# Splitting the first RMS norm's cross-partition sum ("mix0") into high and low F32R matmuls, and reordering the PE work around it

A Trainium2 kernel in raw Bass, reviewed for correctness before it was run.

## The reference

~~~python
import functools
import jax, jax.numpy as jnp
from jax import lax
import numpy as np
D_MODEL = 1024
BATCH = 1
SEQ = 256
DEPTH = 2
DEC_BATCH = 8
DEC_SEQ = 1
PAST_LEN = 1024
PAGE_SIZE = 128
N_A_LAYERS = DEPTH // 2
N_B_LAYERS = DEPTH - N_A_LAYERS
CHUNK = 128
D_SGU = 2 * D_MODEL
SGU_GROUPS = 8
SGU_GROUP_DIM = D_SGU // SGU_GROUPS
N_HEADS = 16
QK_NOPE_DIM = 128
QK_ROPE_DIM = 64
V_HEAD_DIM = 128
Q_LORA_RANK = 384
KV_LORA_RANK = 256
ROPE_THETA = 10000.0
D_FF = -(-8 * D_MODEL // (3 * 256)) * 256
ATTN_SCALE = (QK_NOPE_DIM + QK_ROPE_DIM) ** -0.5
EPS = 1e-6
Q_BLOCK = 128
kernel_name = "yoco_chunk_sgu_mla_decoder_step"
def rmsnorm(x, g):
    xf = x.astype(jnp.float32)
    y = xf * lax.rsqrt(jnp.mean(xf * xf, axis=-1, keepdims=True) + EPS)
    return (y * g.astype(jnp.float32)).astype(x.dtype)
def rope(x, pos):
    inv = ROPE_THETA ** (-jnp.arange(0, QK_ROPE_DIM, 2, dtype=jnp.float32) / QK_ROPE_DIM)
    ang = pos[:, None] * inv[None, :]
    ang = ang.reshape((ang.shape[0],) + (1,) * (x.ndim - 3) + (ang.shape[1],))
    cos, sin = jnp.cos(ang), jnp.sin(ang)
    x1, x2 = jnp.split(x.astype(jnp.float32), 2, axis=-1)
    return jnp.concatenate([x1 * cos - x2 * sin, x2 * cos + x1 * sin], axis=-1).astype(x.dtype)
def swiglu(h, w_in, w_out):
    g, u = jnp.split(h @ w_in, 2, axis=-1)
    return (jax.nn.silu(g) * u) @ w_out
def chunk_sgu(h, w_in, v_norm, w_s, b_s, w_out):
    z = jax.nn.gelu(h @ w_in)
    u, v = jnp.split(z, 2, axis=-1)
    v = rmsnorm(v, v_norm)
    B, L, _ = v.shape
    Lp = -(-L // CHUNK) * CHUNK
    vp = jnp.pad(v, ((0, 0), (0, Lp - L), (0, 0)))
    vc = vp.reshape(B, Lp // CHUNK, CHUNK, SGU_GROUPS, SGU_GROUP_DIM)
    ws = w_s * jnp.tril(jnp.ones((CHUNK, CHUNK), dtype=w_s.dtype))
    mixed = jnp.einsum('gts,bcsgd->bctgd', ws, vc) + jnp.transpose(b_s)[:, :, None]
    mixed = mixed.reshape(B, Lp, D_SGU)[:, :L]
    return (u * mixed) @ w_out, v
def shared_kv(h, norm_g, w_dkv, lat_norm, pos):
    ckr = rmsnorm(h, norm_g) @ w_dkv
    c = rmsnorm(ckr[..., :KV_LORA_RANK], lat_norm)
    kr = rope(ckr[..., KV_LORA_RANK:], pos)
    return c, kr
def mla_query(hn, w_dq, q_norm, w_uq, w_uk, pos):
    B, L, _ = hn.shape
    cq = rmsnorm(hn @ w_dq, q_norm)
    q = (cq @ w_uq).reshape(B, L, N_HEADS, QK_NOPE_DIM + QK_ROPE_DIM)
    q_nope, q_rope = q[..., :QK_NOPE_DIM], q[..., QK_NOPE_DIM:]
    q_rope = rope(q_rope, pos)
    q_lat = jnp.einsum('blhd,chd->blhc', q_nope, w_uk)
    return q_lat, q_rope
def attend_prompt(q_lat, q_rope, c, kr):
    B, L = q_lat.shape[:2]
    qb = min(Q_BLOCK, L)
    nb = L // qb
    ql = q_lat.reshape(B, nb, qb, N_HEADS, KV_LORA_RANK).transpose(1, 0, 2, 3, 4)
    qr = q_rope.reshape(B, nb, qb, N_HEADS, QK_ROPE_DIM).transpose(1, 0, 2, 3, 4)
    kpos = jnp.arange(L)
    def block(args):
        i, qlb, qrb = args
        s = (jnp.einsum('bqhc,bkc->bhqk', qlb, c, preferred_element_type=jnp.float32)
             + jnp.einsum('bqhr,bkr->bhqk', qrb, kr, preferred_element_type=jnp.float32)) * ATTN_SCALE
        qpos = i * qb + jnp.arange(qb)
        s = jnp.where(kpos[None, :] <= qpos[:, None], s, -jnp.inf)
        p = jax.nn.softmax(s, axis=-1).astype(c.dtype)
        return jnp.einsum('bhqk,bkc->bqhc', p, c)
    o = lax.map(block, (jnp.arange(nb), ql, qr))
    return o.transpose(1, 0, 2, 3, 4).reshape(B, L, N_HEADS, KV_LORA_RANK)
def attend_sample(q_lat, q_rope, c_new, kr_new, c_past, kr_past):
    s_past = (jnp.einsum('bqhc,bkc->bhqk', q_lat, c_past, preferred_element_type=jnp.float32)
              + jnp.einsum('bqhr,bkr->bhqk', q_rope, kr_past, preferred_element_type=jnp.float32))
    s_new = (jnp.einsum('bqhc,bkc->bhqk', q_lat, c_new, preferred_element_type=jnp.float32)
             + jnp.einsum('bqhr,bkr->bhqk', q_rope, kr_new, preferred_element_type=jnp.float32))
    n = c_new.shape[1]
    s_new = jnp.where(jnp.tril(jnp.ones((n, n), dtype=bool)), s_new, -jnp.inf)
    s = jnp.concatenate([s_past, s_new], axis=-1) * ATTN_SCALE
    p = jax.nn.softmax(s, axis=-1).astype(c_new.dtype)
    P = c_past.shape[1]
    return (jnp.einsum('bhqk,bkc->bqhc', p[..., :P], c_past)
            + jnp.einsum('bhqk,bkc->bqhc', p[..., P:], c_new))
def trunk(x, pos, attend, norm_mix, sgu_w_in, sgu_v_norm, sgu_w_s, sgu_b_s, sgu_w_out,
          norm_ffn, ffn_w_in, ffn_w_out, kv_norm, w_dkv, kv_latent_norm, w_uk, w_uv,
          w_dq, q_norm, w_uq, w_o, final_norm):
    h = x
    v_rows = []
    c = kr = None
    for l in range(DEPTH):
        hn = rmsnorm(h, norm_mix[l])
        if l < N_A_LAYERS:
            a_out, v = chunk_sgu(hn, sgu_w_in[l], sgu_v_norm[l], sgu_w_s[l], sgu_b_s[l], sgu_w_out[l])
            h = h + a_out
            v_rows.append(v)
        else:
            j = l - N_A_LAYERS
            q_lat, q_rope = mla_query(hn, w_dq[j], q_norm[j], w_uq[j], w_uk, pos)
            o_lat = attend(q_lat, q_rope, c, kr)
            o = jnp.einsum('blhc,chv->blhv', o_lat, w_uv)
            h = h + o.reshape(o.shape[0], o.shape[1], N_HEADS * V_HEAD_DIM) @ w_o[j]
        h = h + swiglu(rmsnorm(h, norm_ffn[l]), ffn_w_in[l], ffn_w_out[l])
        if l == N_A_LAYERS - 1:
            c, kr = shared_kv(h, kv_norm, w_dkv, kv_latent_norm, pos)
    return rmsnorm(h, final_norm), c, kr, jnp.stack(v_rows)
def setup_inputs(seed: int = 0) -> dict:
    key = jax.random.key(seed)
    ks = jax.random.split(key, 26)
    f32 = jnp.float32
    def w(k, shape, fan_in):
        return jax.random.normal(k, shape, f32) * fan_in ** -0.5
    def gain(k, shape):
        return 1.0 + 0.05 * jax.random.normal(k, shape, f32)
    n_pages = PAST_LEN // PAGE_SIZE
    n_used = DEC_BATCH * n_pages
    n_phys = n_used + max(1, n_used // 4)
    perm = jax.random.permutation(ks[3], n_phys)[:n_used]
    page_table = perm.reshape(DEC_BATCH, n_pages).astype(jnp.int32)
    return {
        "x_prompt": jax.random.normal(ks[0], (BATCH, SEQ, D_MODEL), f32),
        "x_sample": jax.random.normal(ks[1], (DEC_BATCH, DEC_SEQ, D_MODEL), f32),
        "cache_kv_latent": jax.random.normal(ks[2], (n_phys, PAGE_SIZE, KV_LORA_RANK), f32),
        "cache_k_rope": jax.random.normal(ks[4], (n_phys, PAGE_SIZE, QK_ROPE_DIM), f32),
        "page_table": page_table,
        "norm_mix": gain(ks[5], (DEPTH, D_MODEL)),
        "sgu_w_in": w(ks[6], (N_A_LAYERS, D_MODEL, 2 * D_SGU), D_MODEL),
        "sgu_v_norm": gain(ks[7], (N_A_LAYERS, D_SGU)),
        "sgu_w_s": 0.5 * w(ks[8], (N_A_LAYERS, SGU_GROUPS, CHUNK, CHUNK), CHUNK),
        "sgu_b_s": 1.0 + 0.1 * jax.random.normal(ks[9], (N_A_LAYERS, SGU_GROUPS, CHUNK), f32),
        "sgu_w_out": w(ks[10], (N_A_LAYERS, D_SGU, D_MODEL), D_SGU),
        "norm_ffn": gain(ks[11], (DEPTH, D_MODEL)),
        "ffn_w_in": w(ks[12], (DEPTH, D_MODEL, 2 * D_FF), D_MODEL),
        "ffn_w_out": w(ks[13], (DEPTH, D_FF, D_MODEL), D_FF),
        "kv_norm": gain(ks[14], (D_MODEL,)),
        "w_dkv": w(ks[15], (D_MODEL, KV_LORA_RANK + QK_ROPE_DIM), D_MODEL),
        "kv_latent_norm": gain(ks[16], (KV_LORA_RANK,)),
        "w_uk": w(ks[17], (KV_LORA_RANK, N_HEADS, QK_NOPE_DIM), KV_LORA_RANK),
        "w_uv": w(ks[18], (KV_LORA_RANK, N_HEADS, V_HEAD_DIM), KV_LORA_RANK),
        "w_dq": w(ks[19], (N_B_LAYERS, D_MODEL, Q_LORA_RANK), D_MODEL),
        "q_norm": gain(ks[20], (N_B_LAYERS, Q_LORA_RANK)),
        "w_uq": w(ks[21], (N_B_LAYERS, Q_LORA_RANK, N_HEADS * (QK_NOPE_DIM + QK_ROPE_DIM)), Q_LORA_RANK),
        "w_o": w(ks[22], (N_B_LAYERS, N_HEADS * V_HEAD_DIM, D_MODEL), N_HEADS * V_HEAD_DIM),
        "final_norm": gain(ks[23], (D_MODEL,)),
    }
def reference(x_prompt, x_sample, cache_kv_latent, cache_k_rope, page_table,
              norm_mix, sgu_w_in, sgu_v_norm, sgu_w_s, sgu_b_s, sgu_w_out,
              norm_ffn, ffn_w_in, ffn_w_out, kv_norm, w_dkv, kv_latent_norm, w_uk, w_uv,
              w_dq, q_norm, w_uq, w_o, final_norm):
    params = (norm_mix, sgu_w_in, sgu_v_norm, sgu_w_s, sgu_b_s, sgu_w_out,
              norm_ffn, ffn_w_in, ffn_w_out, kv_norm, w_dkv, kv_latent_norm, w_uk, w_uv,
              w_dq, q_norm, w_uq, w_o, final_norm)
    pos_p = jnp.arange(x_prompt.shape[1], dtype=jnp.float32)
    y_prompt, kv_latent_prompt, k_rope_prompt, _ = trunk(x_prompt, pos_p, attend_prompt, *params)
    n_seq, n_pages = page_table.shape
    c_past = cache_kv_latent[page_table].reshape(n_seq, n_pages * PAGE_SIZE, KV_LORA_RANK)
    kr_past = cache_k_rope[page_table].reshape(n_seq, n_pages * PAGE_SIZE, QK_ROPE_DIM)
    pos_s = jnp.arange(x_sample.shape[1], dtype=jnp.float32) + PAST_LEN
    attend_s = functools.partial(attend_sample, c_past=c_past, kr_past=kr_past)
    y_sample, kv_latent_sample, k_rope_sample, sgu_v_sample = trunk(x_sample, pos_s, attend_s, *params)
    return (y_prompt, y_sample, kv_latent_prompt, k_rope_prompt, kv_latent_sample, k_rope_sample, sgu_v_sample)
_drawn_inputs = setup_inputs
def setup_inputs(seed=0):
    import zlib
    import numpy as np
    out = dict(_drawn_inputs(seed))
    spreads = {}
    factors = {'q_norm': 8.0}
    for name, (base, spread) in spreads.items():
        noise = np.random.default_rng([zlib.crc32(name.encode()), seed]).standard_normal(out[name].shape)
        drawn = base * np.exp(spread * noise) if base else spread * noise
        out[name] = __import__('jax').numpy.asarray(drawn.astype(out[name].dtype))
    for name, factor in factors.items():
        out[name] = (out[name] * factor).astype(out[name].dtype)
    return out
~~~

## The kernel before

This version passed the check below.

Parts that the change does not touch are left out, as marked.

~~~python
from contextlib import ExitStack
import numpy as np
import concourse.bass as bass
from concourse import mybir
F32 = mybir.dt.float32
F32R = mybir.dt.float32r
I32 = mybir.dt.int32
ACT = mybir.ActivationFunctionType
ALU = mybir.AluOpType
AX = mybir.AxisListType.X
P = 128
D = 1024
NP_, NS = 256, 8
T = NP_ + NS
KD = D // P
DS = 2048
KS = DS // P
GROUPS = 8
FF = 2816
KF = FF // P
H = 16
PAIRS = H // 2
LAT, ROPE, NOPE = 256, 64, 128
KL = LAT // P
QR = 384
KQ = QR // P
PAGES, PHYS = 8, 80
KEYT = LAT + ROPE
PAGE = KEYT + LAT
BUFS = 3
SCALE = float((NOPE + ROPE) ** -0.5)
EPS = 1e-6
NEG = -3.0e38
PAST = 1024
THETA = 10000.0
BLK = 8
SLAB = BLK * P
RING = 4
AHEAD = 3
BANKS = 4
FO = 3
X2_AT = 24736
STAGES = {}
# ... lines 44 to 50 left out
SLABS = _s
NORMS = [("mix0", D, KD), ("v", DS, KS), ("ffn0", D, KD), ("mix1", D, KD), ("q", QR, KQ), ("lat", LAT, KL),
         ("ffn1", D, KD), ("final", D, KD)]
NQ = {name: q for q, (name, _, _) in enumerate(NORMS)}
ACC0 = [sum(n for _, _, n in NORMS[:q]) for q in range(len(NORMS))]
SQ0 = [sum(n for _, _, n in NORMS[:q]) for q in range(len(NORMS))]
STEPS = 2
WARM = 9
# ... lines 59 to 64 left out
def build(nc, xT, w_stream, w_uv, gains, v_gain, lat_gain, q_gain, wsT, ws00_in, bs, cosT, sinT, w_ukT, pages, table,
          y_out, c_out, kr_out, v_out):
    with ExitStack() as ctx:
        def sb(name, shape, dt=F32, c=ctx):
            return c.enter_context(nc.sbuf_tensor(name, shape, dt))
        def sem(name):
            return ctx.enter_context(nc.semaphore(name))
        ps = ctx.enter_context(nc.psum_tensor("ps", [P, 8, 512], F32))
# ... lines 73 to 93 left out
        G = {"mix0": 0, "mix1": 1, "ffn0": 2, "ffn1": 3, "kv": 4, "final": 5}
# ... lines 95 to 100 left out
        rsh = sb("rsh", [P, 2, 2])
        rih = sb("rih", [P, 2, 2])
        nms = sb("nms", [P, NS])
        rss = sb("rss", [P, NS])
        with ExitStack() as a:
            v = sb("v", [P, 4, T], c=a)
            vsr = sb("vsr", [P, KS, NS], c=a)
            wsraw = sb("wsraw", [P, GROUPS, P], c=a)
            wsboth = sb("wsboth", [P, 2, GROUPS, 2, P], F32R, a)
            bsb = sb("bsb", [P, GROUPS, P], c=a)
            ws00 = sb("ws00", [P, GROUPS, 1], c=a)
            vs = sb("vs", [P, KS, NS], c=a)
            mbs = sb("mbs", [P, KS, NS], c=a)
            yv = sb("yv", [P, NS + 2], c=a)
            Rv = sb("Rv", [P, NS + 2], c=a)
            vthi = sb("vthi", [P, KS, 2, P], F32R, a)
            vtlo = sb("vtlo", [P, KS, 2, P], F32R, a)
            u = sb("u", [P, 4, T], c=a)
            ghi = sb("ghi", [P, KS, T], F32R, a)
            glo = sb("glo", [P, KS, T], F32R, a)
        with ExitStack() as f:
            ahi = sb("ahi", [P, KF, T], F32R, f)
            alo = sb("alo", [P, KF, T], F32R, f)
            f_end = sb("f_end", [P, 1], c=f)
        with ExitStack() as g:
            x2_gap = sb("x2_gap", [P, X2_AT], c=g)
            x2hi = sb("x2hi", [P, KD, T], F32R, g)
            x2lo = sb("x2lo", [P, KD, T], F32R, g)
        ohi = sb("ohi", [P, H, T], F32R)
        olo = sb("olo", [P, H, T], F32R)
        qrb = sb("qrb", [P, H, NP_], F32R)
        cT = sb("cT", [P, KL, T])
        kr = sb("kr", [P, T])
        cThi = sb("cThi", [P, KL, NP_], F32R)
        cTlo = sb("cTlo", [P, KL, NP_], F32R)
        krboth = sb("krboth", [P, 2, NP_], F32R)
        pg = sb("pg", [P, BUFS, PAGES, PAGE])
        qsl = sb("qsl", [P, KL, NS, H])
        qsr = sb("qsr", [P, 2, NS, H])
        qns = sb("qns", [P, H, NS])
        krhi, krlo = krboth[:, 0], krboth[:, 1]
        swap = work[:, 6, 0:P]
        total_hi = sb("total_hi", [P, T], F32R)
        total_lo = sb("total_lo", [P, T], F32R)
        SPLIT_SUMS = ("ffn0", "mix1", "q", "ffn1")
        halves = lambda x: x.rearrange("p (a k) -> p a k", a=2)
        flat_hi, flat_lo = (x[:].rearrange("p a b -> p (a b)") for x in (xhi, xlo))
        cqhi, cqlo = (x[:, 0:3 * T].rearrange("p (a b) -> p a b", a=3) for x in (flat_hi, flat_lo))
        kboth = flat_hi[:, 0:4 * NP_].rearrange("p (l a k) -> p l a k", l=2, a=2)
        khi, klo = kboth[:, 0], kboth[:, 1]
        vhi, vlo = (halves(flat_lo[:, x * 2 * NP_:(x + 1) * 2 * NP_]) for x in range(2))
        pthi, ptlo = (halves(x[:, 4 * NP_:4 * NP_ + 6 * P]) for x in (flat_hi, flat_lo))
        half = [slice(z * T // 2, (z + 1) * T // 2) for z in range(2)]
        SUM_BANKS = (4, 7)
        PIECES = ((0, 0, 2), (0, 2, 5), (0, 5, 8), (1, 0, 3), (1, 3, 6), (1, 6, 8))
        result = raw[:].rearrange("p r k -> p (r k)")[:, 0:KD * T].rearrange("p (z k t) -> p z k t", z=2, k=KD)
        acc = ps[:, 5, 0:T]
        Rq = tt[:, 2, :]
        pr = tt[:].rearrange("p a t -> p (a t)")[:, 0:6 * P].rearrange("p (e k) -> p e k", e=2)
        ps_ = sq[:].rearrange("p a t -> p (a t)")[:, 0:2 * P]
        pT = sq[:].rearrange("p a t -> p (a t)")[:, 2 * P:4 * P].rearrange("p (b k) -> p b k", b=2)
        flat = work[:].rearrange("p a t -> p (a t)")
        os_ = flat[:, 0:NS * LAT].rearrange("p (s c) -> p s c", s=NS)
        qlt = flat[:, 0:4 * LAT].rearrange("p (a c) -> p a c", a=4)
        qrs = flat[:, 7 * T:7 * T + PAIRS * NS].rearrange("p (a s) -> p a s", a=PAIRS)
        last_pages = pg[:, BUFS - 1].rearrange("p g k -> p (g k)")
        ukT = last_pages[:, 0:H * LAT].rearrange("p (h c) -> p h c", h=H)
        uvraw = last_pages[:, 0:H * LAT].rearrange("p (h v) -> p h v", v=P)
        scratch = pg[:, 0].rearrange("p g k -> p (g k)")
        taken = [0]
        def room(p, n):
            taken[0] += n
            return scratch[0:p, taken[0] - n:taken[0]]
        by_strip = lambda x: x.rearrange("p (j h) -> p j h", j=5)
        dd, ww = by_strip(room(NS, 5 * H)), by_strip(room(NS, 5 * H))
        lw = room(NS, 4 * H).rearrange("p (j h) -> p j h", j=4)
        ll, mn, wn = (room(NS, H) for _ in range(3))
        l4, rr, nsn = (ps[0:NS, 5, 3 * P + 64 + x * H:3 * P + 64 + (x + 1) * H] for x in range(3))
        wt = room(NS, P).rearrange("p (j h) -> p j h", j=4)
        wnd = room(NS, NS * H).rearrange("p (s h) -> p s h", s=NS)
        nst = room(NS, NS * H).rearrange("p (s h) -> p s h", s=NS)
        cNs = room(NS, LAT)
        selw = room(P, NS * H).rearrange("p (s h) -> p s h", s=NS)
        ols = room(P, KL * H * NS).rearrange("p (c h s) -> p c h s", c=KL, h=H)
        ov = room(P, 4 * P)
        olt = room(P, 2 * LAT)
        raw_ready = [sem(f"raw_ready{r}") for r in range(RING)]
        raw_first, raw_second, hi_first, lo_first = map(sem, ("raw_first", "raw_second", "hi_first", "lo_first"))
        h_in = [sem(f"h_in{q}") for q in range(KD // 2)]
# ... lines 190 to 195 left out
        psum_read = sem("psum_read")
        sq_done, acc_done, sum_done, root_done, norm_step, rms_ready = map(
            sem, ("sq_done", "acc_done", "sum_done", "root_done", "norm_step", "rms_ready"))
        total_hi_done, total_lo_done = map(sem, ("total_hi_done", "total_lo_done"))
        xhi_done, xlo_done = map(sem, ("xhi_done", "xlo_done"))
# ... lines 201 to 232 left out
        EARLY, EARLY_BANK, TWICE = 4, 7, 10
        LATER = 11
        X0 = {"mix0": 0, "ffn0": KD, "mix1": 2 * KD, "ffn1": 4 * KD}
        QA_S, QA_N = STAGES["qa"]
        PR_S = STAGES["pr"][0]
        WO_S = STAGES["wo"][0]
        MID = (0, 2, 3, 4, 6, 7, None, None)
        END = (1, None, None, 5, None, None, None, None)
        JOIN = 5
        CATCH = (6, 10)
        ahead_of = lambda u_: None if u_ - 1 in CATCH else 3 - sum(u_ > c for c in CATCH)
        FIRST_WO, WO_BANK = 8, 7
# ... lines 245 to 251 left out
        def turned_bank(p):
            return ps[:, 5 if p % 2 else 3, 0:T]
        def key_views(bank):
            return ps[:, bank, :].rearrange("p (b k) -> p b k", b=2)
        block = ctx.enter_context(nc.Block())
        @block.sync
# ... lines 258 to 371 left out
            pool.dma_start(v_out, vs[:]).then_inc(v_saved, 16)
            splits(STAGES["so"][0] + AHEAD, STAGES["dq"][0] + AHEAD)
            splits(STAGES["dq"][0] + AHEAD, PR_S)
            pool.wait_ge(ct_done, 1)
            pool.dma_start(c_out, cT[:]).then_inc(ckr_saved, 16)
            kr_ready(pool)
            pool.dma_start(kr_out, kr[0:ROPE, :]).then_inc(ckr_saved, 16)
            splits(PR_S, SLABS)
            pool.wait_ge(v_saved, 16)
            pool.wait_ge(ckr_saved, 32)
        @block.scalar
        def _(act):
            def split(c, i=0, k=0):
                if isinstance(i, int) and c + k * i >= SLABS:
                    return
                wait(act, raw_ready[c % RING], 16 * (c // RING + 1), i, 16 * k // RING)
                wait(act, slab_used, c - RING + 1, i, k)
                act.activation(whi[:, c % RING, :], raw[:, c % RING, :], ACT.Copy).then_inc(hi_ready, 1)
            def square(q, m, src, i=0, k=0):
                wait(act, acc_done, ACC0[q] + (max(m - 1, 0) if isinstance(i, int) else m - 1), i, k)
                act.activation(sq[:, m % 2, :], src, ACT.Square).then_inc(sq_done, 1)
            tables = iter(range(2 * len(NORMS) + 1))
            def table(function):
                at = next(tables)
                act.activation(idle[:, at:at + 1], one[:], function)
            def root(name, then=None):
                q = NQ[name]
                act.wait_ge(sum_done, q + 1)
                wait(act, rms_ready, q)
                act.activation(yr[:], ps[:, 4, 0:T], ACT.Abs_reciprocal_sqrt, bias=eps[:, 0:1],
                               scale=1.0 / NORMS[q][1]).then_inc(root_done, 1)
                if then:
                    table(then)
            def prepare(name, m, i=0, k=0):
                at = i * k + m if k else m
                square(NQ[name], m, h[:, at, :], i, k)
                if name != "final":
                    gained(name, at, m == KD - 1)
                else:
                    act.wait_ge(sq_done, SQ0[NQ[name]] + m + 1)
                    act.activation(h[:, at, :], h[:, at, :], ACT.Copy, scale=gn[:, G[name], at, :]).then_inc(hg_done, 1)
            def total_high(name):
                q = NQ[name]
                act.wait_ge(acc_done, ACC0[q] + NORMS[q][2])
                act.wait_ge(sum_done, q)
                act.activation(total_hi[:], acc, ACT.Copy).then_inc(total_hi_done, 1)
            def gained(name, at, last=False):
                act.activation(xhi[:, at, :], h[:, at, :], ACT.Copy,
                               scale=gn[:, G[name], at, :]).then_inc(xhi_done, 1)
                if last:
                    total_high(name)
                if name == "mix1":
                    act.activation(x2hi[:, at, :], h[:, at, :], ACT.Copy,
                                   scale=gn[:, G["kv"], at, :]).then_inc(xhi_done, 1)
            act.dma_start(gn[:].rearrange("p g k o -> p (g k o)"), gains).then_inc(gains_in, 16)
            act.wait_ge(const_done, 4)
            table(ACT.Abs_reciprocal_sqrt)
            act.wait_ge(gains_in, 16)
            def first_high(m):
                act.wait_ge(h_in[m // 2], 16)
                gained("mix0", m)
            def first_split(c, half, ready, done):
                act.wait_ge(ready, 16)
                w = slice(half * SLAB // 2, (half + 1) * SLAB // 2)
                act.activation(whi[:, c, w], raw[:, c, w], ACT.Copy).then_inc(done, 1)
            first_split(0, 0, raw_first, hi_first)
            for m in range(KD // 2):
                first_high(m)
            first_split(1, 0, raw_second, hi_first)
            first_split(0, 1, raw_ready[0], hi_ready)
            for m in range(KD // 2, KD):
                first_high(m)
            first_split(1, 1, raw_ready[1], hi_ready)
            for m in range(KD):
                act.wait_ge(h_in[m // 2], 16)
                square(NQ["mix0"], m, h[:, m, :])
                if m in (1, 5):
                    split(2 + m // 4)
            split(AHEAD + 1)
            split(AHEAD + 2)
            root("mix0")
            table(ACT.Gelu_apprx_tanh)
            def vt_hi(u_, i):
                wait(act, vt_done, u_ + 1, i, 4)
                act.activation(vthi[:, i * 4 + u_].rearrange("p a b -> p (a b)"), ps[:, 6 + u_ % 2, 0:NP_],
                               ACT.Copy).then_inc(vthi_done, 1)
            def v_chunk(u_, i):
                if not isinstance(i, int) or u_ > 1:
                    split(u_ + AHEAD + 1, i, 4)
                wait(act, psum_read, u_ + 1, i, 4)
                wait(act, vt_done, u_ - 3, i, 4)
                act.activation(v[:, u_ % 4, :], tt[:, u_ % 2, :], ACT.Gelu_apprx_tanh).then_inc(gelu_done, 1)
                wait(act, gelu_done, u_ + 1, i, 4)
                act.activation(vsr[:, i * 4 + u_, :], v[:, u_ % 4, NP_:T], ACT.Copy).then_inc(vsr_done, 1)
                square(NQ["v"], u_, v[:, u_ % 4, :], i, 4)
                if not isinstance(i, int) or u_ > 1:
                    vt_hi(u_ - 2, i)
            for u_ in range(4):
                v_chunk(u_, 0)
            with act.Fori(1, KS // 4) as i:
                for u_ in range(4):
                    v_chunk(u_, i)
            for u_ in range(KS - 2, KS):
                vt_hi(u_, 0)
            def gelu_u(u_, i):
                wait(act, psum_read, KS + u_ + 1, i, 4)
                wait(act, gt_done, u_ - 3, i, 4)
                act.activation(u[:, u_ % 4, :], tt[:, u_ % 2, :], ACT.Gelu_apprx_tanh).then_inc(gelu_done, 1)
            gelu_u(0, 0)
            q = NQ["v"]
            table(ACT.Abs_reciprocal_sqrt)
            act.wait_ge(sum_done, q + 1)
            act.activation(yv[:], ps[:, 4, 0:NS + 2], ACT.Abs_reciprocal_sqrt, bias=eps[:, 0:1], scale=1.0 / DS).then_inc(root_done, 1)
            split(KS + 1 + AHEAD)
            def mixing_high(half):
                for c in range(2):
                    act.activation(wsboth[:, c, 4 * half:4 * half + 4, 0], wsraw[:, 4 * half:4 * half + 4], ACT.Copy,
                                   scale=Rv[:, NS + c:NS + c + 1]).then_inc(wshi_done, 1)
            act.wait_ge(wsm_done, 1)
            act.wait_ge(rms_ready, q + 1)
            mixing_high(0)
            table(ACT.Gelu_apprx_tanh)
            gelu_u(1, 0)
            split(KS + 2 + AHEAD)
# ... lines 496 to 533 left out
            def ffn_in(layer):
# ... lines 535 to 552 left out
                with act.Fori(1, KF // 2) as i:
                    for w in range(2):
                        pair(w, i)
            residual("so", "ffn0", 2)
            ffn_in(0)
            residual("fo0", "mix1", FO)
            s0, n0 = STAGES["dq"]
            root("mix1")
            for d in range(KQ):
                split(s0 + d + AHEAD)
                act.wait_ge(cqr_done, d + 1)
                square(NQ["q"], d, ps[:, d, 0:T])
            total_high("q")
            s0, n0 = STAGES["kv"]
            split(s0 + AHEAD)
# ... lines 568 to 653 left out
            for p in range(PAIRS):
# ... lines 655 to 668 left out
                if p == JOIN + 1:
                    act.wait_ge(ol_done, 1)
                    act.activation(olt, ps[:, 7, :], ACT.Copy).then_inc(olc_done, 1)
                turned_high(p, 0)
                if MID[p] is not None:
                    sample_exponentials(MID[p])
                turned_high(p, 1)
                if p < PAIRS - 1:
                    keys_high(p + 1)
                if MID[p] is not None:
                    sample_turned(MID[p])
                split(PR_S + p + AHEAD)
                heads_high(p)
                if p == JOIN:
                    act.wait_ge(dd_done, 2)
                    act.activation(ww, dd, ACT.Exp).then_inc(ww_done, 1)
                if MID[p] is not None:
                    sample_out(MID[p])
                if END[p] is not None:
                    sample_exponentials(END[p])
            residual("wo", "ffn1", 2)
            ffn_in(1)
            residual("fo1", "final", FO)
        @block.vector
        def _(dve):
            def lo_of(out, full, hi):
                return dve.tensor_tensor(out, full, hi.bitcast(F32), ALU.subtract)
            def add_square(q, m, i=0, k=0):
                if q == NQ["final"] and m == KD - 1:
                    return
                wait(dve, sq_done, SQ0[q] + m + 1, i, k)
                if isinstance(i, int) and m == 0:
                    dve.tensor_copy(acc, sq[:, 0, :]).then_inc(acc_done, 1)
                    return
                wait(dve, acc_done, ACC0[q] + m, i, k)
                last = isinstance(i, int) and m == NORMS[q][2] - (2 if q == NQ["final"] else 1)
                if last:
                    wait(dve, sum_done, q)
                whole = last and not any(q == NQ[name] for name in SPLIT_SUMS)
                dve.tensor_tensor(total[:] if whole else acc, acc, sq[:, m % 2, :], ALU.add).then_inc(acc_done, 1)
            def total_low(name):
                q = NQ[name]
                dve.wait_ge(acc_done, ACC0[q] + NORMS[q][2])
                dve.wait_ge(total_hi_done, SPLIT_SUMS.index(name) + 1)
                dve.wait_ge(sum_done, q)
                lo_of(total_lo[:], acc, total_hi[:]).then_inc(total_lo_done, 1)
            def inverse_root(name, R):
                refined(NQ[name], ps[:, 4, 0:T], yr[:], R[:])
            def refined(q, square, y, R):
                dve.wait_ge(root_done, q + 1)
                n = NORMS[q][1]
                dve.scalar_tensor_tensor(out=square, in0=square, scalar=n * EPS, in1=y, op0=ALU.add,
                                         op1=ALU.mult).then_inc(norm_step, 1)
                dve.wait_ge(norm_step, STEPS * q + 1)
                dve.scalar_tensor_tensor(out=square, in0=square, scalar=-0.5 / n, in1=y, op0=ALU.mult,
                                         op1=ALU.mult).then_inc(norm_step, 1)
                dve.wait_ge(norm_step, STEPS * q + 2)
                dve.scalar_tensor_tensor(out=R, in0=square, scalar=1.5, in1=y, op0=ALU.add,
                                         op1=ALU.mult).then_inc(rms_ready, 1)
                dve.wait_ge(rms_ready, q + 1)
            def scaled(out, n, R, i=0, k=0, src=None):
                return dve.tensor_tensor(out, ps[:, n, 0:T], R[:], ALU.mult).then_inc(psum_read, 1)
            def prepare(name, m, i=0, k=0):
                at = i * k + m if k else m
                add_square(NQ[name], m, i, k)
                if name != "final":
                    gained(name, m, at, i, k)
            def gained(name, m, at, i=0, k=0):
                per = 2 if name == "mix1" else 1
                for z, (gain, hi, lo) in enumerate(((name, xhi, xlo), ("kv", x2hi, x2lo))[:per]):
                    wait(dve, xhi_done, X0[name] + per * m + z + 1, i, per * k)
                    dve.scalar_tensor_tensor(out=lo[:, at, :], in0=h[:, at, :], scalar=gn[:, G[gain], at, :],
                                             in1=hi[:, at, :].bitcast(F32), op0=ALU.mult,
                                             op1=ALU.subtract).then_inc(xlo_done, 1)
                    if z == 0 and m == KD - 1 and name in SPLIT_SUMS:
                        total_low(name)
            dve.memset(ps[:, 5:8, T:512], 0.0).then_inc(zero_done, 1)
            dve.wait_ge(gains_in, 16)
            def first_slab_low(c, half, ready, done):
                dve.wait_ge(ready, c + 1)
                w = slice(half * SLAB // 2, (half + 1) * SLAB // 2)
                lo_of(wlo[:, c, w], raw[:, c, w], whi[:, c, w]).then_inc(done, 1)
            for m in range(KD // 2):
                gained("mix0", m, m)
            first_slab_low(0, 0, hi_first, lo_first)
            first_slab_low(1, 0, hi_first, lo_first)
            for m in range(KD // 2, KD):
                gained("mix0", m, m)
            first_slab_low(0, 1, hi_ready, lo_ready)
            first_slab_low(1, 1, hi_ready, lo_ready)
            for m in range(KD):
                add_square(NQ["mix0"], m)
            inverse_root("mix0", Ra)
            def vt_lo(u_, i):
                at = i * 4 + u_
                wait(dve, vthi_done, u_ + 1, i, 4)
                lo_of(vtlo[:, at].rearrange("p a b -> p (a b)"), ps[:, 6 + u_ % 2, 0:NP_],
                      vthi[:, at].rearrange("p a b -> p (a b)")).then_inc(vtlo_done, 1)
            def scaled_v(u_, i):
                wait(dve, slab_used, u_ + 1, i, 4)
                wait(dve, gelu_done, u_ - 1, i, 4)
                scaled(tt[:, u_ % 2, :], EARLY_BANK if isinstance(i, int) and u_ == EARLY else u_ % BANKS, Ra)
            def v_chunk(u_, i):
                if not isinstance(i, int) or u_ != EARLY:
                    scaled_v(u_, i)
                if not isinstance(i, int) or u_ > 0:
                    add_square(NQ["v"], u_ - 1, i, 4)
                if isinstance(i, int) and u_ == EARLY - 1:
                    scaled_v(EARLY, i)
                if not isinstance(i, int) or u_ > 1:
                    vt_lo(u_ - 2, i)
            for u_ in range(8):
                v_chunk(u_, 0)
            with dve.Fori(2, KS // 4) as i:
                for u_ in range(4):
                    v_chunk(u_, i)
            add_square(NQ["v"], KS - 1)
            def scaled_u(u_, i):
                wait(dve, slab_used, KS + u_ + 1, i, 4)
                wait(dve, gelu_done, KS + u_ - 1, i, 4)
                scaled(tt[:, u_ % 2, :], u_ % BANKS, Ra)
            scaled_u(0, 0)
            for u_ in range(KS - 2, KS):
                vt_lo(u_, 0)
            refined(NQ["v"], ps[:, 4, 0:NS + 2], yv[:], Rv[:])
            scaled_u(1, 0)
            def mixing_low(half):
                g = slice(4 * half, 4 * half + 4)
                for c in range(2):
                    dve.wait_ge(wshi_done, 2 * half + c + 1)
                    dve.scalar_tensor_tensor(out=wsboth[:, c, g, 1], in0=wsraw[:, g], scalar=Rv[:, NS + c:NS + c + 1],
                                             in1=wsboth[:, c, g, 0].bitcast(F32), op0=ALU.mult,
                                             op1=ALU.subtract).then_inc(wslo_done, 1)
            mixing_low(0)
            dve.wait_ge(sgu_in, 64)
            dve.wait_ge(vsr_done, KS)
            dve.tensor_tensor(vs[:], vsr[:], Rv[:, 0:NS].unsqueeze(1).broadcast_to([P, KS, NS]),
# ... lines 806 to 817 left out
            def parts_added(u_, i):
                at = i * 4 + u_
                bank = 4 + u_ % 4
                wait(dve, mix_done, u_ + 1, i, 4)
                mixed, below = (ps[:, bank, x * NP_:(x + 1) * NP_].rearrange("p (a t) -> p a t", a=2) for x in range(2))
                low = sq[:, u_ % 2, 0:NP_].rearrange("p (a t) -> p a t", a=2)
                dve.scalar_tensor_tensor(out=low, in0=below, scalar=gv[:, at, :],
# ... lines 825 to 829 left out
                wait(dve, mixr_done, u_ + 1, i, 4)
                dve.tensor_copy(ps[:, bank, NP_:T], mbs[:, at, :]).then_inc(mbc_done, 1)
            def gate(u_, i):
                bank = 4 + u_ % 4
                wait(dve, mbc_done, u_ + 1, i, 4)
                wait(dve, mixr_done, u_ + 1, i, 4)
                wait(dve, gelu_done, KS + u_ + 1, i, 4)
                dve.tensor_tensor(ps[:, bank, 0:T], ps[:, bank, 0:T], u[:, u_ % 4, :], ALU.mult).then_inc(gt_done, 1)
            def gated_low(u_, i):
                at = i * 4 + u_
# ... lines 840 to 854 left out
            def residual(stage, name, per):
                s0, n0 = STAGES[stage]
                def chunk(m, i, k):
                    at = i * k + m if k else m
                    wait(dve, slab_used, s0 + per * (m + 1), i, per * k)
                    bank = WO_BANK if stage == "wo" and m == 0 else (n0 + m) % BANKS
                    if name == "final" and m == KD - 1:
                        for z in range(2):
                            dve.tensor_tensor(h[:, at, half[z]], ps[:, bank, half[z]], h[:, at, half[z]],
                                              ALU.add).then_inc(hl_done, 1)
                        return
                    dve.tensor_tensor(h[:, at, :], ps[:, bank, 0:T], h[:, at, :],
                                      ALU.add).then_inc(psum_read, 1)
                    prepare(name, m, i, k)
                for m in range(KD):
                    chunk(m, 0, 0)
            def ffn_in(layer):
# ... lines 872 to 892 left out
                with dve.Fori(1, KF // 2) as i:
                    for w in range(2):
                        pair(w, i)
            residual("so", "ffn0", 2)
            ffn_in(0)
            residual("fo0", "mix1", FO)
            s0, n0 = STAGES["dq"]
            dve.wait_ge(rope_in, 64)
            dve.tensor_scalar(gq[:], gq[:], SCALE, None, ALU.mult).then_inc(gqs_done, 1)
            inverse_root("mix1", Ra)
            for d in range(KQ):
                dve.wait_ge(slab_used, s0 + d + 1)
                dve.tensor_tensor(ps[:, d, 0:T], ps[:, d, 0:T], Ra[:], ALU.mult).then_inc(cqr_done, 1)
                add_square(NQ["q"], d)
            total_low("q")
            s0, n0 = STAGES["kv"]
            def latent(e):
# ... lines 910 to 1095 left out
            for p in range(PAIRS):
# ... lines 1097 to 1126 left out
                if END[p] is not None:
                    sample_maximum(END[p])
            residual("wo", "ffn1", 2)
            ffn_in(1)
            residual("fo1", "final", FO)
# ... lines 1132 to 1153 left out
        def _(pe):
            def passes(out, whi_, wlo_, mhi, mlo, start, stop):
                pe.matmul(out, whi_, mhi, start=start, stop=False)
                pe.matmul(out, whi_, mlo, start=False, stop=False)
                return pe.matmul(out, wlo_, mhi, start=False, stop=stop)
            def main(c, n, blocks, rhs, i=0, ks=0, kn=0, ready=None, part=None, bank_free=True, bank=None):
                if bank_free and (not part or part[0] == 0):
                    wait(pe, psum_read, n - BANKS + 1, i, kn)
                out = ps[:, n % BANKS if bank is None else bank, 0:T]
                for b in range(*part or (blocks,)):
                    s, j = c + b // BLK, b % BLK
# ... lines 1165 to 1172 left out
            def norm_sum(name):
                q = NQ[name]
                wait(pe, rms_ready, q)
                pe.wait_ge(acc_done, ACC0[q] + NORMS[q][2])
                if name not in SPLIT_SUMS:
                    pe.matmul(ps[:, 4, 0:T], ones, total[:], start=True, stop=True).then_inc(sum_done, 1)
                    return
                n = SPLIT_SUMS.index(name) + 1
                pe.wait_ge(total_hi_done, n)
                pe.matmul(ps[:, 4, 0:T], ones_r[:], total_hi[:], start=True, stop=False)
                pe.wait_ge(total_lo_done, n)
                pe.matmul(ps[:, 4, 0:T], ones_r[:], total_lo[:], start=False, stop=True).then_inc(sum_done, 1)
            x_of = lambda b: (xhi[:, b, :], xlo[:, b, :])
            def x_ready(name, per=1, off=0):
# ... lines 1187 to 1193 left out
            def busy(times):
                for _ in range(times):
                    pe.matmul(ps[:, 3, 0:P], ones, ones, start=True, stop=True)
            pe.wait_ge(const_done, 1)
            busy(WARM)
            pe.wait_ge(const_done, 9)
            pe.wait_ge(hi_first, 1)
            def held(times):
                for _ in range(times):
                    pe.matmul(ps[:, 3, 0:2 * P], whi[:, 0, 0:P], whi[:, 0, 0:2 * P], start=True, stop=True)
            def high_products(c, half, rows=None, bank=None):
                out = ps[:, c % BANKS if bank is None else bank, 0:T]
                for b in range(4 * half, 4 * half + 4):
                    w = slice(b * P, b * P + P)
                    if rows:
                        rows(b)
                    pe.matmul(out, whi[:, c % RING, w], xhi[:, b, :], start=b == 0, stop=False)
                    pe.matmul(out, whi[:, c % RING, w], xlo[:, b, :], start=False, stop=False)
            def low_products(c, half, bank=None):
                out = ps[:, c % BANKS if bank is None else bank, 0:T]
                for b in range(4 * half, 4 * half + 4):
                    w = slice(b * P, b * P + P)
                    last = pe.matmul(out, wlo[:, c % RING, w], xhi[:, b, :], start=False, stop=b == KD - 1)
                if half:
                    last.then_inc(slab_used, 1)
            def rows_ready(b):
                held((7, 0, 3, 1, 0, 1, 1, 1)[b])
                pe.wait_ge(xlo_done, b + 1)
            high_products(0, 0, rows_ready)
            pe.wait_ge(hi_first, 2)
            high_products(1, 0)
            for c in range(2):
                pe.wait_ge(lo_first, c + 1)
                low_products(c, 0)
            pe.wait_ge(hi_ready, 1)
            high_products(0, 1, rows_ready)
            pe.wait_ge(hi_ready, 2)
            high_products(1, 1)
            for c in range(2):
                pe.wait_ge(lo_ready, c + 1)
                low_products(c, 1)
            def high_first(c, between=None, bank=None):
                pe.wait_ge(hi_ready, c + 1)
                high_products(c, 0, bank=bank)
                if between:
                    norm_sum(between)
                high_products(c, 1, bank=bank)
                pe.wait_ge(lo_ready, c + 1)
                low_products(c, 0, bank)
                low_products(c, 1, bank)
            high_first(2)
            high_first(3, "mix0")
            high_first(4, bank=EARLY_BANK)
            turn_v(0, 0)
            pe.wait_ge(psum_read, 2)
            high_first(5)
            pe.wait_ge(psum_read, EARLY + 1)
            turn_v(1, 0)
            turn_v(2, 0)
            high_first(6)
            turn_v(3, 0)
            for c in range(7, KS):
                main(c, c, KD, x_of)
                if c <= TWICE:
                    turn_v(c - 3, 0)
                if c >= TWICE:
                    turn_v(c - 2, 0)
            def mix(u_, i):
                wait(pe, glo_done, u_ - 3, i, 4)
                g = i * 2 + u_ // 2
                at = i * 4 + u_
                for c in range(2):
                    both = ps[:, 4 + u_ % 4, :].rearrange("p (h a t) -> p h a t", h=2, a=2)[:, :, c, :]
                    pe.matmul(both, vthi[:, at, c, :], wsboth[:, c, g], start=True, stop=False)
                    last = pe.matmul(both[:, 0], vtlo[:, at, c, :], wsboth[:, c, g, 0], start=False, stop=True)
                last.then_inc(mix_done, 1)
            main(KS, KS, KD, x_of)
            for u_ in range(KS - 2, KS):
                turn_v(u_, 0)
            q = NQ["v"]
            pe.wait_ge(rms_ready, q)
            pe.wait_ge(acc_done, ACC0[q] + KS)
            pe.matmul(ps[:, 4, 0:NS], ones, total[:, NP_:T], start=True, stop=True)
            for c in range(2):
                last = pe.matmul(ps[:, 4, NS + c:NS + c + 1], total[:, c * P:c * P + P], ones[:, 0:1], start=True, stop=True)
            last.then_inc(sum_done, 1)
            main(KS + 1, KS + 1, KD, x_of)
            main(KS + 2, KS + 2, KD, x_of)
            def u_chunk(u_):
                ahead = ahead_of(u_)
                if ahead:
# ... lines 1285 to 1327 left out
            for d in range(KQ):
                main(s0 + d, n0 + d, KD, x_of, ready=x_ready("mix1", 2) if d == 0 else None)
                if d == 0:
                    norm_sum("mix1")
            s0, n0 = STAGES["kv"]
            for e in range(3):
                main(s0 + e, n0 + e, KD, lambda b: (x2hi[:, b, :], x2lo[:, b, :]),
                     ready=x_ready("mix1", 2, 1) if e == 0 else None, bank_free=False, bank=(6, 7, 3)[e])
                if e == 0:
                    norm_sum("q")
# ... lines 1338 to 1561 left out
            def first_of_wo(b0, b1):
                main(*STAGES["wo"], KS, headed, ready=lambda b: pe.wait_ge(olo_done, b // 2 + 1), part=(b0, b1),
                     bank_free=False, bank=WO_BANK)
            pe.wait_ge(ctlo_done, 1)
            for e in range(2):
# ... lines 1567 to 1618 left out
def _slabs(w, per_chunk):
    K, M = w.shape
# ... lines 1621 to 1625 left out
def kernel(**inputs):
# ... lines 1627 to 1686 left out
    args = [nc.dram_tensor(k, a.shape, mybir.dt.from_np(a.dtype), kind="ExternalInput").ap() for k, a in arrays.items()]
    args += [nc.dram_tensor(k, shape, F32, kind="ExternalOutput").ap() for k, shape in outs.items()]
# ... lines 1689 to 1697 left out
~~~

## The change

The sum of squares for the first norm was a full fp32 matmul against `ones`. The change moves it to the scheme the norms in `SPLIT_SUMS` already use: ScalarE rounds the accumulator to `total_hi`, VectorE forms the remainder `total_lo`, and TensorE adds the two with F32R matmuls against `ones_r`. "mix0" joins `SPLIT_SUMS`, and explicit `total_high("mix0")` and `total_low("mix0")` calls are placed in the prologue. On PE, the norm sum now comes after both high halves of slab 3, so that useful products cover the wait for the sum.

~~~diff
--- before.py
+++ after.py
@@ -141,9 +141,9 @@
         krhi, krlo = krboth[:, 0], krboth[:, 1]
         swap = work[:, 6, 0:P]
         total_hi = sb("total_hi", [P, T], F32R)
         total_lo = sb("total_lo", [P, T], F32R)
-        SPLIT_SUMS = ("ffn0", "mix1", "q", "ffn1")
+        SPLIT_SUMS = ("mix0", "ffn0", "mix1", "q", "ffn1")
         halves = lambda x: x.rearrange("p (a k) -> p a k", a=2)
         flat_hi, flat_lo = (x[:].rearrange("p a b -> p (a b)") for x in (xhi, xlo))
         cqhi, cqlo = (x[:, 0:3 * T].rearrange("p (a b) -> p a b", a=3) for x in (flat_hi, flat_lo))
         kboth = flat_hi[:, 0:4 * NP_].rearrange("p (l a k) -> p l a k", l=2, a=2)
@@ -412,9 +412,9 @@
                     act.activation(h[:, at, :], h[:, at, :], ACT.Copy, scale=gn[:, G[name], at, :]).then_inc(hg_done, 1)
             def total_high(name):
                 q = NQ[name]
                 act.wait_ge(acc_done, ACC0[q] + NORMS[q][2])
-                act.wait_ge(sum_done, q)
+                wait(act, sum_done, q)
                 act.activation(total_hi[:], acc, ACT.Copy).then_inc(total_hi_done, 1)
             def gained(name, at, last=False):
                 act.activation(xhi[:, at, :], h[:, at, :], ACT.Copy,
                                scale=gn[:, G[name], at, :]).then_inc(xhi_done, 1)
@@ -447,8 +447,9 @@
                 square(NQ["mix0"], m, h[:, m, :])
                 if m in (1, 5):
                     split(2 + m // 4)
             split(AHEAD + 1)
+            total_high("mix0")
             split(AHEAD + 2)
             root("mix0")
             table(ACT.Gelu_apprx_tanh)
             def vt_hi(u_, i):
@@ -709,9 +710,9 @@
             def total_low(name):
                 q = NQ[name]
                 dve.wait_ge(acc_done, ACC0[q] + NORMS[q][2])
                 dve.wait_ge(total_hi_done, SPLIT_SUMS.index(name) + 1)
-                dve.wait_ge(sum_done, q)
+                wait(dve, sum_done, q)
                 lo_of(total_lo[:], acc, total_hi[:]).then_inc(total_lo_done, 1)
             def inverse_root(name, R):
                 refined(NQ[name], ps[:, 4, 0:T], yr[:], R[:])
             def refined(q, square, y, R):
@@ -757,8 +758,9 @@
             first_slab_low(0, 1, hi_ready, lo_ready)
             first_slab_low(1, 1, hi_ready, lo_ready)
             for m in range(KD):
                 add_square(NQ["mix0"], m)
+            total_low("mix0")
             inverse_root("mix0", Ra)
             def vt_lo(u_, i):
                 at = i * 4 + u_
                 wait(dve, vthi_done, u_ + 1, i, 4)
@@ -1234,11 +1236,11 @@
                 low_products(c, 1)
             def high_first(c, between=None, bank=None):
                 pe.wait_ge(hi_ready, c + 1)
                 high_products(c, 0, bank=bank)
+                high_products(c, 1, bank=bank)
                 if between:
                     norm_sum(between)
-                high_products(c, 1, bank=bank)
                 pe.wait_ge(lo_ready, c + 1)
                 low_products(c, 0, bank)
                 low_products(c, 1, bank)
             high_first(2)
~~~

## The check

The check is the build for the chip, then a run in the instruction-level simulator with its race detector on. The run must end, and the outputs must be finite and agree with the reference within bounds. The ways it can end:

A. it passes
B. a data race: two accesses to the same memory (SBUF, PSUM or DRAM) that nothing orders, a PSUM bank conflict among them
C. a semaphore race: a wait that different increments can meet, or an increment or clear that is not ordered with a wait and can change what the wait sees
D. deadlock or hang: instructions wait on each other for ever, whether the build finds the cycle, the simulator stops, or the run times out
E. NaN or inf turns up in an output or on the way
F. wrong values: finite, but they differ from the reference by more than the check allows
G. a read of memory that was never written or still holds another tile's data, or an access out of bounds
H. the build refuses the kernel: no space, an operand or instruction that the hardware rules do not allow, or a check of the builder such as low-precision accumulation
I. the chip stops the program with an error

## The review, before the run

**Semaphore numbering.** `SPLIT_SUMS.index(name) + 1` gives mix0=1, ffn0=2, mix1=3, q=4, ffn1=5, which is program order. The visible `total_hi_done` and `total_lo_done` waits use that index, so inserting at the front renumbers them consistently. This assumes exactly one `total_high` and one `total_low` per name.

**Zero waits.** For mix0, q = 0. `wait(act, sum_done, q)` and `wait(dve, sum_done, q)` use the same helper that `root` already calls with `rms_ready, 0`. Safe.

**Reuse of `total_hi`/`total_lo`.** The next writer is ffn0, which waits for `sum_done` 2. The mix0 matmuls have finished by then. Safe.

**Bank 5 (`acc`).** `whole` is now false for mix0, so the eighth add stays in `acc`. ScalarE reads it after `acc_done` 8, and VectorE waits for `total_hi_done` before reading. The overwrite by norm v follows `root_done`. PE is in banks 0–3, 4 and 7 here. Safe.

**Bank 4.** The start=True/start=False pair has no other bank 4 matmul between its halves. Slab 3's open group is in bank 3. Safe.

**`ones_r`.** Its writer is not shown. PE waits for `const_done` 9 before this point, which probably covers it.

**PE reorder.** `high_products(3, 1)` needs only `hi_ready` 4 and the x rows, which are already waited for. Safe.

**ScalarE.** `first_high` calls `gained("mix0", m)` with `last=False`, so only the new explicit call issues `total_high`. `split(4)`, ahead of it, needs `slab_used` 1.

**VectorE: the least trusted place.** `total_low` has another caller, inside VectorE's `gained`:

`if z == 0 and m == KD - 1 and name in SPLIT_SUMS: total_low(name)`

Unlike ScalarE's version, it has no `last` argument; it is triggered by membership in `SPLIT_SUMS`. The prologue calls `gained("mix0", m, m)` for m = 4..7. Before the change the test was false for mix0. At m = 7 = KD − 1 it is now true, so `total_low("mix0")` is emitted there, in addition to the new explicit call.

The emitted VectorE order becomes:
1. `gained` rows 0–3, the first slab halves, and `gained` rows 4–7.
2. `total_low("mix0")`, whose first line is `dve.wait_ge(acc_done, ACC0[q] + NORMS[q][2])` = `acc_done` ≥ 8.
3. `first_slab_low(0, 1)` and `first_slab_low(1, 1)`.
4. `for m in range(KD): add_square(NQ["mix0"], m)`.

In the visible code `acc_done` is incremented only by `add_square`, on VectorE itself. All eight increments come after the wait in the same in-order stream. At that point `acc_done` is 0, so the wait for 8 can never be met.

The other engines follow. ScalarE issues squares 0 and 1, then square 2 waits for `acc_done` 1. PE sees all eight `xlo_done` increments, finishes its high products for slabs 0 and 1, and stops at `lo_ready` 1, which `first_slab_low(0, 1)` would have given. `total_hi_done` never rises either, since ScalarE's `total_high` also needs `acc_done` 8.

For ffn0, mix1 and ffn1 this hook is correct, because `prepare` runs `add_square` for row m before `gained`. The mix0 prologue deliberately runs all its `gained` rows before any `add_square`, so the hook fires eight adds too early.

Even without the block, two `total_low` calls would increment `total_lo_done` twice and shift every later count. The hang comes first, before any new data access executes, so a race or wrong value has little chance to show earlier.

**Numerics.** The hi/lo split against `ones_r` matches the other norms in `SPLIT_SUMS`. No concern.

Chances: A 2%, B 1%, C 2%, D 92%, E 0.5%, F 1%, G 0.5%, H 1%, I 0%.

Forecast: D

## The result

The version deadlocked.

~~~text
DeadlockException: Deadlock detected!
simulate(): machine quiescent with 41 timeline(s) still parked — deadlock:
  core 0 I-1478: parked on SemWait { wait: SyncWait { sync_type: semaphore, id: 127, ant_name: Some("lo_ready"), wait_mode: sem_ge_imm, wait_value: Some(2), wait_reg: None }, receive_overhead_ns: 8 }
  core 0 I-1656: parked on SemWait { wait: SyncWait { sync_type: semaphore, id: 131, ant_name: Some("acc_done"), wait_mode: sem_ge_imm, wait_value: Some(1), wait_reg: None }, receive_overhead_ns: 8 }
  core 0 I-1658: parked on DeviceAcquire { device: Engine { engine: Activation, component: WAIT_STAGE }, role: OTHER, parts: DeviceParts { mask: 65535, mode: 0 } }
  core 0 I-3017: parked on SemWait { wait: SyncWait { sync_type: semaphore, id: 131, ant_name: Some("acc_done"), wait_mode: sem_ge_imm, wait_value: Some(8), wait_reg: None }, receive_overhead_ns: 11 }
  core 0 I-4582: parked on DeviceAcquire { device: Engine { engine: PE, component: WAIT_STAGE }, role: OTHER, parts: DeviceParts { mask: 65535, mode: 0 } }
  core 0 I-4582: parked on SemWait { wait: SyncWait { sync_type: semaphore, id: 127, ant_name: Some("lo_ready"), wait_mode: sem_ge_imm, wait_value: Some(1), wait_reg: None }, receive_overhead_ns: 29 }
  core 0 I-4583: parked on DeviceAcquire { device: Engine { engine: PE, component: WAIT_STAGE }, role: OTHER, parts: DeviceParts { mask: 65535, mode: 0 } }
  core 0 I-4584: parked on DeviceAcquire { device: Engine { engine: PE, component: WAIT_STAGE }, role: OTHER, parts: DeviceParts { mask: 65535, mode: 0 } }
  core 0 I-4585: parked on DeviceAcquire { device: Engine { engine: PE, component: WAIT_STAGE }, role: OTHER, parts: DeviceParts { mask: 65535, mode: 0 } }
  core 0 I-4587: parked on DeviceAcquire { device: Engine { engine: PE, component: WAIT_STAGE }, role: OTHER, parts: DeviceParts { mask: 65535, mode: 0 } }
  core 0 I-4588: parked on DeviceAcquire { device: Engine { engine: PE, component: WAIT_STAGE }, role: OTHER, parts: DeviceParts { mask: 65535, mode: 0 } }
  core 0 I-4589: parked on DeviceAcquire { device: Engine { engine: PE, component: WAIT_STAGE }, role: OTHER, parts: DeviceParts { mask: 65535, mode: 0 } }
  core 0 I-4590: parked on DeviceAcquire { device: Engine { engine: PE, component: WAIT_STAGE }, role: OTHER, parts: DeviceParts { mask: 65535, mode: 0 } }
  core 0 I-4596: parked on DeviceAcquire { device
~~~

## Why

The fault is one condition in VectorE's `gained`, which the change did not edit:

`if z == 0 and m == KD - 1 and name in SPLIT_SUMS:` followed by `total_low(name)`

While "mix0" was outside `SPLIT_SUMS`, the test was false for the prologue's rows. The edit `SPLIT_SUMS = ("mix0", "ffn0", "mix1", "q", "ffn1")` makes it true at m = 7. `total_low("mix0")` is therefore emitted inside the prologue loop `for m in range(KD // 2, KD):`, in addition to the new explicit call further down.

In VectorE's code order, the waiter comes first. Its first instruction is `dve.wait_ge(acc_done, ACC0[q] + NORMS[q][2])`, which is 0 + 8 = 8. After it stand `first_slab_low(0, 1, hi_ready, lo_ready)`, `first_slab_low(1, 1, hi_ready, lo_ready)` and then the loop `add_square(NQ["mix0"], m)`. In the code shown only `add_square` increments `acc_done`, so the holder of all eight increments stands behind the waiter in the same in-order stream. The count stays at 0.

The tool's lines agree:

- **I-3017** is parked on `acc_done` with value 8. ScalarE and PE also wait for 8, but both are parked earlier in their own streams, so this is VectorE's wait.
- **I-1656** is parked on `acc_done` with value 1. On ScalarE, `square` waits for `max(m - 1, 0)`, so squares 0 and 1 go through and square 2 needs 1. I-1658 is queued behind it at the Activation wait stage.
- **I-4582** is parked on `lo_ready` with value 1. PE has finished its high products for slabs 0 and 1 and needs the increment from `first_slab_low(0, 1, ...)`, which stands behind VectorE's wait.
- **I-1478** is parked on `lo_ready` with value 2. The line that issues it is left out, so its engine is not known. The second `first_slab_low` would bring the count to 2.

ScalarE and PE are victims. VectorE blocks itself, so no reordering of the other engines' work would free it.

No repair is shown. A small one that the evidence supports (not run) keeps the hook away from the prologue:

`if z == 0 and m == KD - 1 and name in SPLIT_SUMS and name != "mix0":`

A `last` argument like the one in ScalarE's `gained`, passed only by `prepare`, would do the same. The explicit `total_low("mix0")` after the `add_square` loop then stands behind all eight increments. This cures the cycle; it does not merely quiet the check. Deleting the explicit call and keeping the hook would leave the deadlock in place.

The guard also removes a second defect. Two calls would increment `total_lo_done` twice for mix0, so every later PE wait on it could pass one sum early.

Three parts of the diff have nothing to do with the hang: replacing `wait_ge(sum_done, q)` by `wait(...)`, the `total_high("mix0")` placement, and moving `high_products(c, 1, bank=bank)` ahead of `norm_sum`. With the guard, the visible waits show no further cycle: `split(4)` needs `slab_used` 1, and `norm_sum` needs `acc_done` 8, `total_hi_done` 1 and `total_lo_done` 1. Whether the repaired kernel passes, with correct values and no race, is not settled. The printed list of parked timelines is also cut off.

## On a chip

A chip would hang too, because VectorE would wait for increments that, in the code shown, only its own later instructions give. This rests on the code's order and on the Trainium skill, "Debugging Trainium Hangs", which names an unsatisfiable set of semaphore waits as a cause of kernel hangs; no chip run is shown.

## The review in hindsight

The review was right in both letter and cause. The deciding step was to look for every caller of `total_low` after "mix0" joined `SPLIT_SUMS`, and to notice that VectorE's `gained` is "triggered by membership in `SPLIT_SUMS`" while ScalarE's version needs `last`. It then wrote out VectorE's emitted order and counted `acc_done` as 0 at a wait for 8.

Its predictions for the other engines match the tool's list: square 2 at `acc_done` 1 and PE at `lo_ready` 1. It did not mention the further waiter at `lo_ready` 2, whose code is left out, and nothing turned on it.

## What to carry to other kernels

When a name is added to a list that several places test for membership, find every such test and work out what each now emits, including in code the diff does not touch. A helper that begins with a wait must stand after those of its own engine's increments that the wait needs, in that engine's stream, so write out the emitted order and count the semaphore at that point. Where two engines hold twin helpers, compare their triggers: here ScalarE's was an explicit argument and VectorE's a list membership.
